# A change to a kernel

A Trainium2 kernel in Tile for eight cores. Each change is traced through the code before it is run; then its result is given, and at the end why.

## The inputs

From the reference program:

~~~python
D_MODEL = 2048
BATCH = 1
SEQ = 256
DEPTH = 2
N_A_LAYERS = max(1, DEPTH // 2)
N_B_LAYERS = DEPTH - N_A_LAYERS
D_SGU = D_MODEL
SGU_CHUNK = 128
SGU_GROUPS = 16
SGU_GROUP_DIM = D_SGU // SGU_GROUPS
HEAD_DIM = 128
N_HEADS = D_MODEL // HEAD_DIM
MOBA_BLOCK = 256
MOBA_TOPK = 3
Q_CHUNK = 8
D_FF = -(-8 * D_MODEL // (3 * 256)) * 256
EPS = 1e-6
kernel_name = "yoco_sgu_moba_hybrid"
_drawn_inputs = setup_float32
def setup_float32(seed: int = 0) -> dict:
    key = jax.random.key(0)
    ks = iter(jax.random.split(key, 32))
    f32 = jnp.float32
    nrm = lambda shape, scale: jax.random.normal(next(ks), shape, f32) * scale
    gain = lambda shape: 1.0 + 0.02 * jax.random.normal(next(ks), shape, f32)
    return {
        "x": jax.random.normal(next(ks), (BATCH, SEQ, D_MODEL), f32),
        "a_norm": gain((N_A_LAYERS, D_MODEL)),
        "a_w_in": nrm((N_A_LAYERS, D_MODEL, 2 * D_SGU), D_MODEL ** -0.5),
        "a_ln_g": gain((N_A_LAYERS, D_SGU)),
        "a_ln_b": nrm((N_A_LAYERS, D_SGU), 0.02),
        "a_w_s": nrm((N_A_LAYERS, SGU_GROUPS, SGU_CHUNK, SGU_CHUNK), SGU_CHUNK ** -0.5),
        "a_b_s": gain((N_A_LAYERS, SGU_GROUPS, SGU_CHUNK)),
        "a_w_out": nrm((N_A_LAYERS, D_SGU, D_MODEL), D_SGU ** -0.5),
        "kv_norm": gain((D_MODEL,)),
        "w_k": nrm((D_MODEL, D_MODEL), D_MODEL ** -0.5),
        "w_v": nrm((D_MODEL, D_MODEL), D_MODEL ** -0.5),
        "k_norm": gain((HEAD_DIM,)),
        "b_norm": gain((N_B_LAYERS, D_MODEL)),
        "b_w_q": nrm((N_B_LAYERS, D_MODEL, D_MODEL), D_MODEL ** -0.5),
        "b_q_norm": gain((N_B_LAYERS, HEAD_DIM)),
        "b_w_o": nrm((N_B_LAYERS, D_MODEL, D_MODEL), D_MODEL ** -0.5),
        "ffn_norm": gain((DEPTH, D_MODEL)),
        "ffn_w_gate": nrm((DEPTH, D_MODEL, D_FF), D_MODEL ** -0.5),
        "ffn_w_up": nrm((DEPTH, D_MODEL, D_FF), D_MODEL ** -0.5),
        "ffn_w_down": nrm((DEPTH, D_FF, D_MODEL), D_FF ** -0.5),
    }
def setup_float32(seed=0):
    import zlib
    import numpy as np
    out = dict(_drawn_inputs(seed))
    spreads = {}
    factors = {'a_norm': 3.049,
     'a_ln_g': 7.11,
     'a_ln_b': 6.998,
     'a_b_s': 4.636,
     'kv_norm': 8.0,
     'k_norm': 8.0,
     'b_norm': 8.0,
     'b_q_norm': 8.0,
     'ffn_norm': 3.37}
    for name, (base, spread) in spreads.items():
        noise = np.random.default_rng([zlib.crc32(name.encode()), seed]).standard_normal(out[name].shape)
        drawn = base * np.exp(spread * noise) if base else spread * noise
        out[name] = __import__('jax').numpy.asarray(drawn.astype(out[name].dtype))
    for name, factor in factors.items():
        out[name] = (out[name] * factor).astype(out[name].dtype)
    return out
def setup_inputs():
    return {k: jnp.asarray(v).astype(jnp.bfloat16) for k, v in setup_float32(0).items()}
~~~

## The kernel

This version passes the check below.

~~~python
from concourse import mybir, bass, masks
CORES = ("core_a", "core_b", "hbm")
EPS = 1e-6
def input_shard_spec():
    return {
        "a_ln_g": (None, CORES),
        "a_ln_b": (None, CORES),
        "a_w_s": (None, CORES, None, None),
        "a_b_s": (None, CORES, None),
        "a_w_out": (None, None, CORES),
        "w_k": (None, CORES),
        "w_v": (None, CORES),
        "b_w_q": (None, None, CORES),
        "b_w_o": (None, None, CORES),
        "ffn_norm": (None, CORES),
        "ffn_w_gate": (None, None, CORES),
        "ffn_w_up": (None, None, CORES),
    }
def kernel(tc, ins, outs):
    nc = tc.nc
    BF, F32, HF = mybir.dt.bfloat16, mybir.dt.float32, mybir.dt.float16
    A = mybir.ActivationFunctionType
    O = mybir.AluOpType
    X = mybir.AxisListType.X
    ET = mybir.EngineType
    CH = (0, 1)
    RSQ = 2048 ** -0.5
    import contextlib
    with contextlib.ExitStack() as es:
        wp = es.enter_context(tc.sbuf_pool(name="wp", bufs=1))
        sp = es.enter_context(tc.sbuf_pool(name="sp", bufs=2))
        mm = es.enter_context(tc.psum_pool(name="mm", bufs=4))
        tr = es.enter_context(tc.psum_pool(name="tr", bufs=2))
        st = es.enter_context(tc.psum_pool(name="st", bufs=2))
        es.enter_context(tc.manual_schedule(engines={ET.PE, ET.Activation, ET.DVE, ET.Pool, ET.SP}))
        win_t = wp.tile([128, 8192], BF, name="win")
        win = win_t[:].rearrange("p (k c) -> p k c", c=512)
        wout = wp.tile([128, 16, 256], BF, name="wout")
        gu = wp.tile([128, 16, 1408], BF, name="gu")
        dn = wp.tile([128, 12288], BF, name="dn")
        qh = wp.tile([128, 12288], BF, name="qh")
        wo = wout
        qkv = qh[:].rearrange("p (k c) -> p k c", c=768)
        x_t = wp.tile([128, 6144], BF, name="x_t")
        xn0 = wp.tile([128, 2048], BF, name="xn0")
        aa_t = wp.tile([128, 4096], BF, name="aa_t")
        hg = [x_t[:, 0:6144].rearrange("p (r i s) -> p r i s", r=8, i=6), qh[:, 0:6144].rearrange("p (r i s) -> p r i s", r=8, i=6)]
        dn0 = dn[:].rearrange("p (i c) -> p i c", c=2048)
        dn1 = dn[:].rearrange("p (r i c) -> p r i c", r=8, i=6)
        ag1 = [wp.tile([128, 8, 2, 128], BF, name=f"ag1_{c}") for c in CH]
        ag2 = [wp.tile([128, 8, 2, 128], BF, name=f"ag2_{c}") for c in CH]
        ag3 = [wp.tile([128, 8, 2, 128], BF, name=f"ag3_{c}") for c in CH]
        aa = [aa_t[:, c * 2048:(c + 1) * 2048].rearrange("p (j r f) -> p j r f", j=2, r=8) for c in CH]
        part_ = [win_t[:, 4096 + c * 2048:4096 + (c + 1) * 2048].rearrange("p (j r f) -> p j r f", j=2, r=8) for c in CH]
        wf = win_t[:, 0:4096].bitcast(F32)
        su_, gl_ = [wf[:, q * 768:(q + 1) * 768].rearrange("p (i s) -> p i s", i=6) for q in range(2)]
        pe_ = wf[:, 1536:2048].rearrange("p (h k) -> p h k", h=2)
        ga = [t[:].rearrange("p r i f -> p r (i f)") for t in ag3]
        bnr = [wp.tile([128, 8, 6], F32, name=f"bnr{c}") for c in CH]
        srow = [[wp.tile([8, 128], F32, name=f"srow{k}_{c}") for c in CH] for k in range(3)]
        ident = wp.tile([128, 128], BF, name="ident")
        idf = wp.tile([128, 128], F32, name="idf")
        ones = wp.tile([128, 128], BF, name="ones")
        onesf = wp.tile([128, 128], F32, name="onesf")
        tri = wp.tile([128, 128], F32, name="tri")
        cmask = wp.tile([128, 128], BF, name="cmask")
        masks.make_identity(nc, ident[:])
        warm = gu[:, 15, 0:512]
        nc.vector.memset(warm, 1.0)
        for _ in range(14):
            wps = st.tile([128, 512], F32, name="wps", tag="st")
            nc.tensor.matmul(wps[:], lhsT=warm[:, 0:128], rhs=warm, start=True, stop=True)
        nc.vector.memset(onesf[:], 1.0)
        nc.vector.memset(ones[:], 1.0)
        shared = [qh, x_t, *ag1, *ag2, *ag3, aa_t, *bnr, *srow[0], *srow[1], *srow[2]]
        NS = 40
        cc = es.enter_context(tc.collective(replica_groups=[list(range(8))], shared_outs=[t[:] for t in shared], sems=NS))
        sems = list(cc.sems)
        def bcast(dst, src, tens, pat="R p i s -> S p R i s", kind="repeat"):
            sem = sems.pop(0)
            inc = cc.remote_dma_broadcast_einops(dst, src, remote_sem=sem, **{kind: pat})
            cc.wait_inc(sem, inc, acquire=[dst])
        masks.make_identity(nc, idf[:])
        mh = wp.tile([128, 4], F32, name="mh")
        nc.vector.memset(mh[:], -0.5)
        def rsqrt(o, i, n=1):
            nc.gpsimd.tensor_tensor(o, i, mh[:, 0:n], O.pow)
        def bcast_row(r):
            d = sp.tile([128, 128], F32, name="dg", tag="w5", bufs=3)
            nc.vector.tensor_scalar(d[:], idf[:], r, None, O.mult)
            rp = st.tile([128, 512], F32, name="rp", tag="st")
            nc.tensor.matmul(rp[:, 0:128], lhsT=onesf[:], rhs=d[:], start=True, stop=True)
            return rp
        masks.make_causal_mask(nc, cmask[:], -1e30)
        nc.gpsimd.memset(tri[:], 1.0)
        nc.gpsimd.affine_select(out=tri[:], in_=tri[:], compare_op=O.is_ge, fill=0.0, base=0, pattern=[[1, 128]], channel_multiplier=-1)
        x = ins["x"][0]
        nc.scalar.preload_act_table(A.Gelu_apprx_tanh)
        xn = [xn0[:], x_t[:, 0:2048]]
        for h in range(2):
            nc.sync.dma_start(out=xn[0][:, h * 1024:(h + 1) * 1024], in_=x[0:128, h * 1024:(h + 1) * 1024])
        pid = nc.sync.partition_id()
        G = wp.tile([54, 128], BF, name="G")
        rowv = lambda a: a.rearrange("(r f) -> r f", f=128)
        nc.scalar.dma_start(out=G[0:16, :], in_=rowv(ins["a_norm"][0]))
        ws = wp.tile([128, 2, 128], BF, name="ws")
        lng = wp.tile([128, 256], BF, name="lng")
        lnb = wp.tile([128, 256], BF, name="lnb")
        bsr = wp.tile([1, 256], BF, name="bsr")
        def late_loads(part):
            if part == 0:
                nc.gpsimd.dma_start(out=ws[:], in_=ins["a_w_s"][0].rearrange("g t s -> t g s"))
                nc.gpsimd.dma_start(out=G[48:52, :], in_=ins["ffn_norm"].rearrange("l (r f) -> (l r) f", f=128))
                nc.gpsimd.dma_start(out=bsr[:], in_=ins["a_b_s"][0].flatten().unsqueeze(0))
                return
            nc.gpsimd.dma_start(out=lng[:], in_=ins["a_ln_g"][0].partition_broadcast(128))
            nc.gpsimd.dma_start(out=lnb[:], in_=ins["a_ln_b"][0].partition_broadcast(128))
            nc.gpsimd.dma_start(out=G[16:32, :], in_=rowv(ins["b_norm"][0]))
            nc.gpsimd.dma_start(out=G[32:48, :], in_=rowv(ins["kv_norm"]))
            nc.gpsimd.dma_start(out=G[52:53, :], in_=rowv(ins["k_norm"]))
            nc.gpsimd.dma_start(out=G[53:54, :], in_=rowv(ins["b_q_norm"][0]))
        kview = lambda a: a.rearrange("(k p) c -> p k c", p=128)
        xown = [wp.tile([128, 256], BF, name=f"xown{c}") for c in CH]
        wlist = []
        def wd(o, i):
            d = nc.sync.dma_start(out=o, in_=i)
            if len(wlist) >= 4:
                tc.add_manual_dep(d.ins, wlist[-4].ins.name,
                                  mybir.DependencyInfo(mybir.DependencyClass.Sync, mybir.DependencyReason.DATA), reason="weight queue depth")
            wlist.append(d)
        def load_k(dst, src, step):
            for k in range(0, 16, step):
                wd(dst[:, k:k + step, :], src[:, k:k + step, :])
        wi = kview(ins["a_w_in"][0])
        for k in range(0, 16, 4):
            if k == 12:
                wd(xn[1], x[128:256, :])
            for h in range(2):
                wd(win[:, k:k + 4, h * 256:(h + 1) * 256],
                                  wi[:, k:k + 4, bass.ds(pid * 256 + h * 2048, 256)])
        for c in CH:
            wd(xown[c][:], x[c * 128:(c + 1) * 128, bass.ds(pid * 256, 256)])
        load_k(wout, kview(ins["a_w_out"][0]), 4)
        def load_gu(l):
            g, u = kview(ins["ffn_w_gate"][l]), kview(ins["ffn_w_up"][l])
            for (lo, hi), (ul, uh) in (((0, 256), (0, 320)), ((256, 704), (320, 704))):
                st_ = 4 if hi == 256 else 2
                for k in range(0, 16, st_):
                    wd(gu[:, k:k + st_, lo:hi], g[:, k:k + st_, lo:hi])
                    wd(gu[:, k:k + st_, 704 + ul:704 + uh], u[:, k:k + st_, ul:uh])
        load_gu(0)
        for i in range(6):
            n = 128 if i < 5 else 64
            for h in range(2):
                wd(dn0[0:n, i, h * 1024:(h + 1) * 1024], ins["ffn_w_down"][0][bass.ds(pid * 704 + i * 128, n), h * 1024:(h + 1) * 1024])
        for j, w in enumerate((ins["b_w_q"][0], ins["w_k"], ins["w_v"])):
            wv = kview(w)
            for k in range(0, 16, 4):
                wd(qkv[:, k:k + 4, j * 256:(j + 1) * 256], wv[:, k:k + 4, :])
        gT = wp.tile([128, 54], F32, name="gT")
        an, bn, kvn, fn, kg, qg = gT[:, 0:16], gT[:, 16:32], gT[:, 32:48], gT[:, 48:52], gT[:, 52:53], gT[:, 53:54]
        def gains(lo, hi):
            p = tr.tile([128, 1024], BF, name="gtp", tag="tr")
            nc.tensor.transpose(p[:, 0:hi], G[0:hi, :], ident[0:hi, 0:hi])
            nc.vector.tensor_copy(gT[:, lo:hi], p[:, lo:hi])
        xT, rsn, rsb, cmp_ = [None, None], [None, None], [None, None], [None, None]
        rr_ = [None, None]
        def stage0_ss(c):
            ss = sp.tile([128, 2], F32, name="ss")
            junk = ag3[c][:].rearrange("p r i s -> p (r i s)")
            nc.scalar.activation(junk[:, 0:1024], xn[c][:, 0:1024], A.Square, scale=RSQ, accum_out=ss[:, 0:1])
            nc.vector.scalar_tensor_tensor(junk[:, 1024:2048], xn[c][:, 1024:2048], 1.0 / 2048, xn[c][:, 1024:2048], O.mult, O.mult, accum_out=ss[:, 1:2])
            m = sp.tile([128, 1], F32, name="rm")
            nc.vector.scalar_tensor_tensor(m[:], ss[:, 0:1], EPS, ss[:, 1:2], O.add, O.add)
            r = sp.tile([128, 1], F32, name="rr")
            rsqrt(r[:], m[:])
            rr_[c] = r
        def stage0(c):
            r = rr_[c]
            if c == 0:
                gains(0, 16)
            db = sp.tile([128, 128], BF, name="db")
            nc.vector.tensor_scalar(db[:], ident[:], r[:], None, O.mult)
            xT[c] = x_t[:, 2048 + c * 2048:2048 + (c + 1) * 2048].bitcast(HF).rearrange("p (k s) -> p k s", k=16)
            for h in range(4):
                p = tr.tile([128, 4, 128], F32, name="xtp", tag="tr")
                for k in range(4):
                    nc.tensor.matmul(p[:, k, :], lhsT=xn[c][:, (h * 4 + k) * 128:(h * 4 + k + 1) * 128], rhs=db[:], start=True, stop=True)
                if h % 2 == 0:
                    nc.vector.tensor_tensor(xT[c][:, h * 4:h * 4 + 4, :], p[:],
                                            an[:, h * 4:h * 4 + 4].unsqueeze(2).to_broadcast([128, 4, 128]), O.mult)
                else:
                    for k in range(4):
                        nc.scalar.activation(xT[c][:, h * 4 + k, :], p[:, k, :], A.Copy, scale=an[:, h * 4 + k:h * 4 + k + 1])
            rb = sp.tile([128, 1], BF, name="rb")
            nc.vector.tensor_copy(rb[:], r[:])
            rf = sp.tile([128, 1], F32, name="rf")
            nc.vector.tensor_copy(rf[:], rb[:])
            nc.vector.reciprocal(rf[:], rf[:])
            rsn[c] = wp.tile([128, 1], F32, name=f"rsn{c}")
            nc.vector.tensor_tensor(rsn[c][:], rf[:], r[:], O.mult)
        def stage0b(c):
            rp = bcast_row(rsn[c][:])
            rsb[c] = wp.tile([128, 128], F32, name=f"rsb{c}")
            nc.vector.tensor_copy(rsb[c][:], rp[:, 0:128])
        uT, vv, xo = [None] * 2, [None] * 2, [None] * 2
        def stage1(c):
            up = mm.tile([128, 512], F32, name="up", tag="mm")
            vp = mm.tile([128, 512], F32, name="vp", tag="mm")
            for k in range(16):
                f = dict(start=k == 0, stop=k == 15)
                for m in range(2):
                    nc.tensor.matmul(up[:, m * 128:(m + 1) * 128], lhsT=win[:, k, m * 128:(m + 1) * 128], rhs=xT[c][:, k, :],
                                     start=k == 0 and m == 0, stop=k == 15 and m == 1)
                nc.tensor.matmul(vp[:, 0:256], lhsT=xT[c][:, k, :], rhs=win[:, k, 256:512], **f)
                if k == 4:
                    stage0b(c)
                if k == 10 and c == 0:
                    stage0_ss(1)
                if k % 4 == 3 and k < 15:
                    yield "pe", 1.05
            vv[c] = sp.tile([128, 256], F32, name=f"vv{c}", tag="vv")
            nc.scalar.activation(vv[c][:], vp[:, 0:256], A.Gelu_apprx_tanh, scale=rsn[c][:])
            bs = sp.tile([128, 6], F32, name="bs")
            nc.vector.bn_stats(bs[:], vv[c][:])
            bcast(bnr[c][:], bs[:], bnr[c], "R p f -> S p R f")
            ut = sp.tile([128, 256], F32, name="ut", tag="w1", bufs=2)
            nc.vector.tensor_tensor(ut[:].rearrange("p (m s) -> p m s", m=2), up[:, 0:256].rearrange("p (m s) -> p m s", m=2),
                                    rsb[c][:].unsqueeze(1).to_broadcast([128, 2, 128]), O.mult)
            uT[c] = sp.tile([128, 256], F32, name=f"uT{c}", tag="uT")
            nc.scalar.activation(uT[c][:], ut[:], A.Gelu_apprx_tanh)
            yield "pe", 1.05
            yield "lat", 3.7
            yield from stage_mix(c)
        xg = [None] * 2
        def make_xg(c, r, gain):
            xg[c] = sp.tile([128, 2, 128], F32, name=f"xg{c}", tag=f"xg{c}", bufs=1)
            for m in range(2):
                nc.vector.tensor_scalar(xg[c][:, m, :], r[:, m, :], gain[:, m:m + 1], None, O.mult)
        def own_x(c):
            p = tr.tile([128, 2, 128], BF, name="xop", tag="tr")
            for m in range(2):
                nc.tensor.transpose(p[:, m, :], xown[c][:, m * 128:(m + 1) * 128], ident[:])
            xo[c] = sp.tile([128, 2, 128], F32, name=f"xo{c}", tag=f"xr{c}")
            nc.vector.tensor_copy(xo[c][:], p[:])
            make_xg(c, xo[c], fn[:, 0:2])
        wT = wp.tile([128, 2, 128], BF, name="wT")
        def setup_ws():
            p = tr.tile([128, 2, 128], BF, name="wsp", tag="tr")
            for g in range(2):
                nc.tensor.transpose(p[:, g, :], ws[:, g, :], ident[:])
            nc.vector.tensor_tensor(wT[:], p[:], tri[:].unsqueeze(1).to_broadcast([128, 2, 128]), O.mult)
        def stage_mix(c):
            mp = mm.tile([128, 512], F32, name="mp", tag="mm")
            for g in range(2):
                nc.tensor.matmul(mp[:, g * 128:(g + 1) * 128], lhsT=ones[0:1, :], rhs=bsr[:, g * 128:(g + 1) * 128], start=g == 0, stop=False)
            ag = sp.tile([128, 2], F32, name="ag")
            nc.vector.bn_aggr(ag[:], bnr[c][:])
            rs = sp.tile([128, 1], F32, name="rs")
            nc.vector.tensor_scalar(ag[:, 1:2], ag[:, 1:2], EPS, None, O.add)
            rsqrt(rs[:], ag[:, 1:2])
            t = sp.tile([128, 256], F32, name="nt", tag="w1", bufs=2)
            nc.vector.scalar_tensor_tensor(t[:], vv[c][:], ag[:, 0:1], lng[:], O.subtract, O.mult)
            n = sp.tile([128, 256], HF, name="nn", tag="w3", bufs=3)
            nc.vector.scalar_tensor_tensor(n[:], t[:], rs[:], lnb[:], O.mult, O.add)
            yield "lat", 1.3
            for g in range(2):
                nc.tensor.matmul(mp[:, g * 128:(g + 1) * 128], lhsT=n[:, g * 128:(g + 1) * 128], rhs=wT[:, g, :], start=False, stop=g == 1)
            y = sp.tile([128, 2, 128], BF, name="y", tag="snd", bufs=4)
            nc.vector.tensor_tensor(y[:].rearrange("p g t -> p (g t)"), mp[:, 0:256], uT[c][:], O.mult)
            bcast(ag1[c][:], y[:], ag1[c])
            yield "pe", 0.2
        mb, rn = [None] * 2, [None] * 2
        def stats(c, r, srow_c, nat=False):
            yield "lat", 0.8
            sq = sp.tile([128, 2, 128], BF, name="sq", tag="w3", bufs=3)
            nc.scalar.activation(sq[:], r[:], A.Square, scale=RSQ)
            p = st.tile([128, 512], F32, name="sqp", tag="st")
            for m in range(2):
                nc.tensor.matmul(p[0:1, 0:128], lhsT=ones[:, 0:1], rhs=sq[:, m, :], start=m == 0, stop=m == 1)
            rr = sp.tile([1, 128], F32, name="srs")
            nc.vector.tensor_copy(rr[:], p[0:1, 0:128])
            bcast(srow_c[:], rr[:], srow_c, "R p f -> S (R p) f")
            yield "lat", 4.5
            p = st.tile([128, 512], F32, name="rsp", tag="st")
            nc.tensor.matmul(p[:, 0:1], lhsT=srow_c[:], rhs=onesf[0:8, 0:1], start=True, stop=True)
            m = sp.tile([128, 1], F32, name="rm")
            nc.vector.tensor_scalar(m[:], p[:, 0:1], EPS, None, O.add)
            rn[c] = sp.tile([128, 1], F32, name="rn")
            rsqrt(rn[c][:], m[:])
            if nat:
                mb[c] = sp.tile([128, 2], F32, name="mb")
                nc.vector.tensor_scalar(mb[c][:, 0:1], m[:], EPS, None, O.mult)
                nc.vector.tensor_tensor(mb[c][:, 1:2], m[:], rn[c][:], O.mult)
            yield "lat", 1.2
            rp = bcast_row(rn[c][:])
            rsb[c] = sp.tile([128, 128], F32, name="rsb_")
            nc.vector.tensor_copy(rsb[c][:], rp[:, 0:128])
            yield "pe", 0.3
            yield "set", ("rsb", c)
        xr = [None] * 2
        def stage_out(c, w, src, dst, gain, srow_c, name, res):
            pm = []
            s = sp.tile([128, 2, 128], BF, name="sx", tag="snd", bufs=4)
            for m in range(2):
                p = mm.tile([128, 512], F32, name="op", tag="mm")
                pm.append(p)
                for k in range(16):
                    nc.tensor.matmul(p[:, 0:128], lhsT=w[:, k, m * 128:(m + 1) * 128],
                                     rhs=src[:, k // 2, k % 2, :], start=k == 0, stop=k == 15)
                nc.vector.scalar_tensor_tensor(s[:, m, :], p[:, 0:128], gain[:, m:m + 1], xg[c][:, m, :], O.mult, O.add)
                if m == 0:
                    yield "pe", 1.05
            bcast(dst[:], s[:], dst)
            r = sp.tile([128, 2, 128], F32, name=f"{name}{c}", tag=f"xr{c}")
            for m in range(2):
                nc.vector.tensor_tensor(r[:, m, :], pm[m][:, 0:128], res[:, m, :], O.add)
            xr[c] = r
            yield "pe", 1.05
            yield "clear", ("rsb", c)
            yield "spawn", stats(c, r, srow_c)
        hT = [None] * 2
        def stage_gu(c, src, srow_c, l):
            h = hT[c] = sp.tile([128, 6, 128], BF, name="hT")
            su = su_
            ga_ = gl_
            def evac(i, p):
                P = 128 if i < 5 else 64
                g = sp.tile([128, 128], F32, name="sc", tag="w5", bufs=3)
                nc.vector.tensor_tensor(g[0:P, :], p[0:P, 0:128], rsb[c][0:P, :], O.mult)
                t = sp.tile([128, 128], F32, name="tt")
                nc.scalar.activation(t[0:P, :], g[0:P, :], A.Tanh, scale=0.5)
                if i < 5:
                    nc.vector.tensor_tensor(su[64:128, i, :], p[0:64, 128:256], rsb[c][0:64, :], O.mult)
                    nc.vector.tensor_tensor(su[0:64, i + 1, :], p[64:128, 128:256], rsb[c][64:128, :], O.mult)
                else:
                    nc.vector.tensor_tensor(su[0:64, 0, :], p[64:128, 0:128], rsb[c][64:128, :], O.mult)
                nc.vector.scalar_tensor_tensor(ga_[0:P, i, :], t[0:P, :], 1.0, g[0:P, :], O.add, O.mult)
                if i > 0:
                    nc.vector.scalar_tensor_tensor(h[0:P, i, :], ga_[0:P, i, :], 0.5, su[0:P, i, :], O.mult, O.mult)
                if i == 5:
                    nc.vector.scalar_tensor_tensor(h[:, 0, :], ga_[:, 0, :], 0.5, su[:, 0, :], O.mult, O.mult)
                if l == 0 and not c:
                    pass
                if l == 1 and i in (2, 4):
                    bcast(hg[c][:, :, i - 1:i + 1, :], h[:, i - 1:i + 1, :], qh)
                if l == 1 and i == 5:
                    bcast(hg[c][:, :, 0, :], h[:, 0, :], qh, "R p s -> S p R s")
                    bcast(hg[c][0:64, :, 5, :], h[0:64, 5, :], qh, "R p s -> S p R s")
            todo = []
            for i in range(6):
                if l == 0 and c == 0:
                    yield "at", (0, 23.0, 26.0, 31.0, 33.0, 35.0)[i]
                p = mm.tile([128, 512], F32, name="gp", tag="mm")
                cols = (i * 128, 768 + i * 128) if i < 5 else (640,)
                for m, lo in enumerate(cols):
                    for k in range(16):
                        nc.tensor.matmul(p[:, m * 128:(m + 1) * 128], lhsT=gu[:, k, lo:lo + 128],
                                         rhs=src[:, k // 2, k % 2, :], start=k == 0, stop=k == 15)
                todo.append((i, p))
                if ("rsb", c) in flags:
                    for a in todo:
                        evac(*a)
                    todo = []
                elif i == 1:
                    yield "pe", 2.1
                    yield "wait", ("rsb", c)
                    for a in todo:
                        evac(*a)
                    todo = []
                    continue
                yield "pe", 2.1 if i < 5 else 1.05
            assert not todo
        def stage_down0(c):
            h = hT[c]
            part = part_[c]
            for j in range(2):
                for b in range(2):
                    p = mm.tile([128, 512], F32, name="dp", tag="mm")
                    for r in range(4):
                        m = 2 * (4 * b + r) + j
                        for i in (1, 2, 3, 4, 5, 0):
                            K = 128 if i < 5 else 64
                            nc.tensor.matmul(p[:, r * 128:(r + 1) * 128], lhsT=dn0[0:K, i, m * 128:(m + 1) * 128], rhs=h[0:K, i, :],
                                             start=i == 1, stop=i == 0)
                    dst = part[:, j, 4 * b:4 * b + 4, :].rearrange("p r s -> p (r s)")
                    if b == 0:
                        nc.scalar.activation(dst, p[:], A.Copy)
                    else:
                        nc.scalar.activation(dst[:, 0:256], p[:, 0:256], A.Copy)
                        nc.vector.tensor_copy(dst[:, 256:512], p[:, 256:512])
                    if b == 1:
                        bcast(aa[c][:, j, :, :], part[:, j, :, :], aa[c], "R p S f -> S p R f", "rearrange")
                    yield "pe", 1.6
        def stage_sum0(c, dst, srow_c):
            r = sp.tile([128, 2, 128], F32, name=f"x2_{c}", tag=f"xr{c}")
            s = sp.tile([128, 2, 128], BF, name="sx", tag="snd", bufs=4)
            for j in range(2):
                red = sp.tile([128, 128], F32, name="red", tag="w5", bufs=3)
                nc.vector.tensor_reduce(red[:], aa[c][:, j, :, :].rearrange("p r s -> p s r"), X, O.add)
                nc.vector.tensor_tensor(s[:, j, :], red[:], xr[c][:, j, :], O.add)
                nc.vector.tensor_tensor(r[:, j, :], red[:], xr[c][:, j, :], O.add)
                if j == 0:
                    yield "lat", 1.6
            bcast(dst[:], s[:], dst)
            xr[c] = r
            make_xg(c, r, fn[:, 2:4])
            yield "clear", ("rsb", c)
            yield "spawn", stats(c, r, srow_c, True)
        kT = wp.tile([128, 2, 256], HF, name="kT")
        vN = wp.tile([128, 2, 256], BF, name="vN")
        qT, rq = [None] * 2, [None] * 2
        QKG = wp.tile([128, 1], F32, name="QKG")
        sk = [0]
        def scale_qkv():
            if sk[0] == 0:
                nc.vector.tensor_scalar(QKG[:], qg, kg, 128 ** -0.5, O.mult, O.mult)
            for k in range(sk[0], sk[0] + 2):
                if k < 16:
                    nc.vector.tensor_scalar(qkv[:, k, 0:256], qkv[:, k, 0:256], bn[:, k:k + 1], None, O.mult)
                    nc.vector.tensor_scalar(qkv[:, k, 256:512], qkv[:, k, 256:512], kvn[:, k:k + 1], None, O.mult)
                    nc.scalar.activation(qkv[:, k, 512:768], qkv[:, k, 512:768], A.Copy, scale=kvn[:, k:k + 1])
            sk[0] += 2
        def stage_qkv(c, src):
            yield "wait", "scaled"
            p = mm.tile([128, 4, 128], F32, name="qp", tag="mm")
            for m in range(4):
                for k in range(16):
                    nc.tensor.matmul(p[:, m, :], lhsT=qkv[:, k, m * 128:(m + 1) * 128], rhs=src[:, k // 2, k % 2, :], start=k == 0, stop=k == 15)
                if m < 3:
                    yield "pe", 1.05
            sq = sp.tile([128, 4, 128], BF, name="qsq", bufs=1)
            nc.scalar.activation(sq[:], p[:], A.Square, scale=128 ** -0.5)
            yield "pe", 1.05
            pv = mm.tile([128, 512], F32, name="pv", tag="mm")
            for k in range(16):
                nc.tensor.matmul(pv[:, 0:256], lhsT=src[:, k // 2, k % 2, :], rhs=qkv[:, k, 512:768], start=k == 0, stop=k == 15)
                if k == 7:
                    yield "pe", 1.05
            yield "pe", 1.05
            p2 = st.tile([128, 512], F32, name="qp2", tag="st")
            for m in range(4):
                nc.tensor.matmul(p2[:, m:m + 1], lhsT=sq[:, m, :], rhs=ones[:, 0:1], start=True, stop=True)
            yield "wait", ("rsb", c)
            t = sp.tile([128, 4], F32, name="qt", bufs=1)
            nc.vector.tensor_scalar(t[:], p2[:, 0:4], mb[c][:, 0:1], None, O.add)
            rq[c] = sp.tile([128, 4], F32, name="rq")
            rsqrt(rq[c][:], t[:], 4)
            ks = sp.tile([128, 2, 128], F32, name="ks", bufs=1)
            nc.scalar.activation(ks[:], p[:, 2:4, :], A.Copy, scale=QKG[:])
            qT[c] = sp.tile([128, 2, 128], HF, name="qT")
            nc.vector.tensor_tensor(qT[c][:], p[:, 0:2, :], rsb[c][:].unsqueeze(1).to_broadcast([128, 2, 128]), O.mult)
            nc.scalar.activation(vN[:, c, :], pv[:, 0:256], A.Copy, scale=rn[c][:])
            dk = sp.tile([128, 2, 128], F32, name="dk", bufs=1)
            for h in range(2):
                nc.vector.tensor_scalar(dk[:, h, :], idf[:], rq[c][:, 2 + h:3 + h], None, O.mult)
            nc.vector.tensor_scalar(rq[c][:, 0:2], rq[c][:, 0:2], mb[c][:, 1:2], None, O.mult)
            yield "lat", 1.5
            kb = st.tile([128, 512], F32, name="kb", tag="st")
            nc.tensor.matmul(kb[:, 0:256], lhsT=onesf[:], rhs=dk[:], start=True, stop=True)
            nc.vector.tensor_tensor(kT[:, :, c * 128:(c + 1) * 128], kb[:, 0:256].rearrange("p (h s) -> p h s", h=2), ks[:], O.mult)
            yield "pe", 0.5
            yield "set", ("kT", c)
            yield "lat", 0.6
        def stage_attn(c):
            nk = c + 1
            s = tr.tile([128, 2, nk * 128], F32, name="sp", tag="tr")
            for h in range(2):
                for k in range(nk):
                    d = k == c
                    nc.tensor.matmul(s[:, h, k * 128:(k + 1) * 128], lhsT=qT[c][:, h, :], rhs=kT[:, h, k * 128:(k + 1) * 128], start=True, stop=not d)
                    if d:
                        nc.tensor.matmul(s[:, h, k * 128:(k + 1) * 128], lhsT=ident[:], rhs=cmask[:], start=False, stop=True)
            nm = sp.tile([128, 2], F32, name="nm")
            nc.vector.tensor_reduce(nm[:], s[:], X, O.max, negate=True)
            nc.vector.tensor_tensor(nm[:], nm[:], rq[c][:, 0:2], O.mult)
            pe = pe_
            rs = sp.tile([128, 2], F32, name="rsum")
            for h in range(2):
                nc.scalar.activation(pe[:, h, 0:nk * 128], s[:, h, :], A.Exp, bias=nm[:, h:h + 1], scale=rq[c][:, h:h + 1], accum_out=rs[:, h:h + 1])
            ri = sp.tile([128, 2], F32, name="ri")
            nc.vector.reciprocal(ri[:], rs[:])
            pb = sp.tile([128, 2, 256], BF, name="pb", bufs=1)
            for h in range(2):
                nc.vector.tensor_scalar(pb[:, h, 0:nk * 128], pe[:, h, 0:nk * 128], ri[:, h:h + 1], None, O.mult)
            yield "lat", 2.2
            pp = tr.tile([128, 2, nk, 128], BF, name="pp", tag="tr")
            for h in range(2):
                for k in range(nk):
                    nc.tensor.transpose(pp[:, h, k, :], pb[:, h, k * 128:(k + 1) * 128], ident[:])
            pT = sp.tile([128, 2, nk, 128], BF, name=f"pT{c}", bufs=1)
            nc.vector.tensor_copy(pT[:], pp[:])
            yield "lat", 0.6
            o = tr.tile([128, 512], F32, name="ov", tag="tr")
            for h in range(2):
                for k in range(nk):
                    nc.tensor.matmul(o[:, h * 128:(h + 1) * 128], lhsT=vN[:, k, h * 128:(h + 1) * 128], rhs=pT[:, h, k, :], start=k == 0, stop=k == nk - 1)
            ob = sp.tile([128, 2, 128], BF, name="ob", tag="snd", bufs=4)
            nc.vector.tensor_copy(ob[:].rearrange("p g t -> p (g t)"), o[:, 0:256])
            bcast(ag1[c][:], ob[:], ag1[c])
            yield "pe", 0.3
        x3n = [None] * 2
        def x3nat(c, r):
            p = tr.tile([128, 512], F32, name="x3p", tag="tr")
            for m in range(2):
                nc.tensor.transpose(p[:, m * 128:(m + 1) * 128], r[:, m, :], idf[:])
            x3n[c] = sp.tile([128, 256], F32, name=f"x3n{c}", tag="vv")
            nc.scalar.activation(x3n[c][:], p[:, 0:256], A.Copy)
        def stage_down1(c):
            p = mm.tile([128, 512], F32, name="fp", tag="mm")
            for i in (1, 2, 3, 4, 0, 5):
                K = 128 if i < 5 else 64
                for r in range(8):
                    nc.tensor.matmul(p[:, 0:256], lhsT=hg[c][0:K, r, i, :], rhs=dn1[0:K, r, i, :], start=i == 1 and r == 0, stop=i == 5 and r == 7)
                yield "pe", 1.05
            f = sp.tile([128, 256], BF, name="fin", tag="snd", bufs=4)
            nc.vector.tensor_tensor(f[:], p[:, 0:256], x3n[c][:], O.add)
            bcast(ga[c], f[:], ga[c], "R p f -> S p R f")
            nc.sync.dma_start(out=outs[0][0][c * 128:(c + 1) * 128, :], in_=ga[c].rearrange("p r f -> p (r f)"))
        flags = set()
        def weave(threads):
            now, live = 0.0, []
            for pr, g in enumerate(threads):
                live.append([0.0, pr, g, None])
            while live:
                ok = [t for t in live if t[3] is None or t[3] in flags]
                assert ok, "weave: every thread waits"
                rdy = [t for t in ok if t[0] <= now + 0.15]
                if not rdy:
                    now = min(t[0] for t in ok)
                    continue
                t = min(rdy, key=lambda t: t[1])
                t[3] = None
                try:
                    what, v = next(t[2])
                except StopIteration:
                    live.remove(t)
                    continue
                if what == "pe":
                    now += v
                    t[0] = now
                elif what == "lat":
                    t[0] = now + v
                elif what == "at":
                    t[0] = max(now, v)
                elif what == "set":
                    flags.add(v)
                elif what == "clear":
                    flags.discard(v)
                elif what == "wait":
                    t[3] = v
                elif what == "spawn":
                    live.append([now, t[1] - 10, v, None])
        LAG = 3.3
        def chain(c):
            if c == 0:
                yield "at", 6.5
            yield from stage1(c)
            if c == 0:
                yield "set", "s1"
            yield "lat", LAG
            if c == 1:
                nc.scalar.preload_act_table(A.Tanh)
            yield from stage_out(c, wout, ag1[c], ag2[c], fn[:, 0:2], srow[0][c], "x1_", xo[c])
            if c == 1:
                load_k(wo, kview(ins["b_w_o"][0]), 4)
            yield "lat", LAG
            yield from stage_gu(c, ag2[c], srow[0][c], 0)
            yield "set", ("gu0", c)
            if c == 1:
                load_gu(1)
            yield "lat", 1.0
            yield "at", 45.0
            yield from stage_down0(c)
            if c == 1:
                dd = ins["ffn_w_down"][1]
                for r in range(8):
                    wd(dn1[:, r, 0:5, :], dd[r * 704:r * 704 + 640, bass.ds(pid * 256, 256)].rearrange("(i p) c -> p i c", p=128))
                    wd(dn1[0:64, r, 5, :], dd[r * 704 + 640:r * 704 + 704, bass.ds(pid * 256, 256)])
            yield "lat", 1.8
            yield from stage_sum0(c, ag3[c], srow[1][c])
            yield "lat", LAG
            yield from stage_qkv(c, ag3[c])
            yield "wait", ("kT", 0)
            yield from stage_attn(c)
            yield "lat", LAG
            yield from stage_out(c, wo, ag1[c], ag2[c], fn[:, 2:4], srow[2][c], "x3_", xr[c])
            yield "lat", LAG
            yield from stage_gu(c, ag2[c], srow[2][c], 1)
            x3nat(c, xr[c])
            yield "lat", LAG
            yield from stage_down1(c)
        late_loads(0)
        stage0_ss(0)
        late_loads(1)
        stage0(0)
        def chainB():
            yield "at", 10.7
            stage0(1)
            yield "pe", 1.2
            yield from chain(1)
        def side():
            yield "at", 12.0
            gains(16, 54)
            setup_ws()
            own_x(0)
            own_x(1)
            yield "pe", 0.4
        def scaler():
            yield "at", 49.0
            for _ in range(8):
                scale_qkv()
                yield "lat", 0.9
            yield "set", "scaled"
        weave([chain(0), chainB(), side(), scaler()])
~~~

## The check

Each version is built for the chip and then run in the instruction-level simulator with its race detector on. The run must end, and the outputs must be finite and agree with the reference within bounds. A version can fail by a data race, a semaphore race, a deadlock, NaN or inf, wrong values, a read of memory that it has not written, or a refusal by the build. The simulator fills memory that was never written with NaN and refuses most reads of bytes that still belong to an earlier tile. Tile gives a tile its slot at its first write; tiles of one tag take their slots in the order in which the code first writes them, while other ready work may be reordered; a deadlock over slots is found when the kernel is built.

## Change 1, to the kernel above

~~~diff
--- before.py
+++ after.py
@@ -292,7 +292,7 @@
                 mb[c] = sp.tile([128, 2], F32, name="mb")
                 nc.vector.tensor_scalar(mb[c][:, 0:1], m[:], EPS, None, O.mult)
                 nc.vector.tensor_tensor(mb[c][:, 1:2], m[:], rn[c][:], O.mult)
-            yield "lat", 1.2
+            yield "lat", 1.5
             rp = bcast_row(rn[c][:])
             rsb[c] = sp.tile([128, 128], F32, name="rsb_")
             nc.vector.tensor_copy(rsb[c][:], rp[:, 0:128])
@@ -322,6 +322,7 @@
         hT = [None] * 2
         def stage_gu(c, src, srow_c, l):
             h = hT[c] = sp.tile([128, 6, 128], BF, name="hT")
+            nc.gpsimd.memset(h[64:128, 5, :], 0.0)
             su = su_
             ga_ = gl_
             def evac(i, p):
@@ -346,7 +347,7 @@
                     bcast(hg[c][:, :, i - 1:i + 1, :], h[:, i - 1:i + 1, :], qh)
                 if l == 1 and i == 5:
                     bcast(hg[c][:, :, 0, :], h[:, 0, :], qh, "R p s -> S p R s")
-                    bcast(hg[c][0:64, :, 5, :], h[0:64, 5, :], qh, "R p s -> S p R s")
+                    bcast(hg[c][:, :, 5, :], h[:, 5, :], qh, "R p s -> S p R s")
             todo = []
             for i in range(6):
                 if l == 0 and c == 0:
@@ -380,8 +381,7 @@
                     for r in range(4):
                         m = 2 * (4 * b + r) + j
                         for i in (1, 2, 3, 4, 5, 0):
-                            K = 128 if i < 5 else 64
-                            nc.tensor.matmul(p[:, r * 128:(r + 1) * 128], lhsT=dn0[0:K, i, m * 128:(m + 1) * 128], rhs=h[0:K, i, :],
+                            nc.tensor.matmul(p[:, r * 128:(r + 1) * 128], lhsT=dn0[:, i, m * 128:(m + 1) * 128], rhs=h[:, i, :],
                                              start=i == 1, stop=i == 0)
                     dst = part[:, j, 4 * b:4 * b + 4, :].rearrange("p r s -> p (r s)")
                     if b == 0:
@@ -509,9 +509,8 @@
         def stage_down1(c):
             p = mm.tile([128, 512], F32, name="fp", tag="mm")
             for i in (1, 2, 3, 4, 0, 5):
-                K = 128 if i < 5 else 64
                 for r in range(8):
-                    nc.tensor.matmul(p[:, 0:256], lhsT=hg[c][0:K, r, i, :], rhs=dn1[0:K, r, i, :], start=i == 1 and r == 0, stop=i == 5 and r == 7)
+                    nc.tensor.matmul(p[:, 0:256], lhsT=hg[c][:, r, i, :], rhs=dn1[:, r, i, :], start=i == 1 and r == 0, stop=i == 5 and r == 7)
                 yield "pe", 1.05
             f = sp.tile([128, 256], BF, name="fin", tag="snd", bufs=4)
             nc.vector.tensor_tensor(f[:], p[:, 0:256], x3n[c][:], O.add)
@@ -554,7 +553,7 @@
         LAG = 3.3
         def chain(c):
             if c == 0:
-                yield "at", 6.5
+                yield "at", 8.5
             yield from stage1(c)
             if c == 0:
                 yield "set", "s1"
@@ -570,7 +569,7 @@
             if c == 1:
                 load_gu(1)
             yield "lat", 1.0
-            yield "at", 45.0
+            yield "at", 46.5
             yield from stage_down0(c)
             if c == 1:
                 dd = ins["ffn_w_down"][1]
@@ -591,23 +590,24 @@
             yield "lat", LAG
             yield from stage_down1(c)
         late_loads(0)
+        nc.gpsimd.memset(dn0[64:128, 5, :], 0.0)
         stage0_ss(0)
         late_loads(1)
         stage0(0)
         def chainB():
-            yield "at", 10.7
+            yield "at", 12.7
             stage0(1)
-            yield "pe", 1.2
+            yield "pe", 2.4
             yield from chain(1)
         def side():
-            yield "at", 12.0
+            yield "at", 18.0
             gains(16, 54)
             setup_ws()
             own_x(0)
             own_x(1)
             yield "pe", 0.4
         def scaler():
-            yield "at", 49.0
+            yield "at", 58.0
             for _ in range(8):
                 scale_qkv()
                 yield "lat", 0.9
~~~

### Trace

**Step 1. The diff by hunk.**
- `stats`: a latency of 1.2 becomes 1.5, which affects weave order only.
- `stage_gu`: a Pool memset of `h[64:128, 5, :]` is added (sp tag `hT`, 2 slots), and becomes that tile's first write.
- `stage_gu`, l == 1: the broadcast of group 5 covers 128 partitions instead of 64. Destinations are `x_t` and `qh`; the semaphore count is unchanged.
- `stage_down0`: K is 128 for i = 5, reading `dn0[:, 5, ...]` and `h[:, 5, :]`.
- `stage_down1`: K is 128 for i = 5, reading `hg[c][:, r, 5, :]` and `dn1[:, r, 5, :]`.
- `chain(0)` starts at 8.5 instead of 6.5; the hold before `stage_down0` is 46.5.
- A Pool memset of `dn0[64:128, 5, :]` follows `late_loads(0)`.
- `chainB` starts at 12.7 with `"pe", 2.4`; `side` at 18.0; `scaler` at 58.0.

**Step 2. The pad of h.** Do any writes land on `h[64:128, 5, :]` after the memset? `evac` at i = 5 has P = 64 and writes `h[0:64, 5, :]`; the group-0 write is `h[:, 0, :]`. So the pad stays zero. Four `hT` tiles use 2 slots. The third, for l = 1 and c = 0, needs the first one's readers, the matmuls of `stage_down0(0)`, which the same chain issued earlier. There is no slot cycle. A bf16 memset on 64 partitions of SBUF keeps GpSimd away from PSUM.

**Step 3. The pad of dn.** The loads of `dn0` write `dn0[0:n, i, ...]` with n = 64 at i = 5; the memset writes partitions 64 to 127, so the bytes are disjoint and all of `dn` becomes written. For layer 1, `dn1[64:128, r, 5, :]` covers columns r*1536+1280 to r*1536+1535 of the same tile. r = 0 gives 1280 to 1535, the old `dn0` row group 0; r = 3 gives 5888 to 6143, group 2; r = 7 gives 12032 to 12287, the zeroed part of group 5. These are stale but finite weights of one tile, multiplied by the zero half of `hg`. The products are zero.

**Step 4. The wider broadcast.** `hg[c][:, :, 5, :]` is [128, 8, 128] and `h[:, 5, :]` is [128, 128], the same shapes as the group-0 broadcast above it. Could the upper 64 partitions still be in use on a receiver? A sender reaches this line after receiving `ag2[c]` from all cores, and each core sends that only after its own `stage_qkv(c)` and attention on the data path. `acquire=[dst]` names the whole new region. No new conflict shows.

**Step 5. Who writes wT before its first read?** The weave fixes the order in which code is traced, so it decides which write precedes which read. `wT` is written in one place, `nc.vector.tensor_tensor(wT[:], p[:], tri...)` in `setup_ws`, called only by `side`. It is read in `stage_mix` by `rhs=wT[:, g, :]`, after `yield "lat", 1.3`. With both start times moved, does `side` still run first? Priorities are chain(0) 0, chainB 1, side 2, scaler 3. A thread is ready if its time is at most now + 0.15, and the lowest priority number wins.

**Step 6. The weave by hand, new numbers.**
- now 0: the four threads park at 8.5, 12.7, 18.0 and 58.0.
- now 8.5: chain(0) runs k 0 to 3, `"pe", 1.05`. now 9.55: k 4 to 7. now 10.6: k 8 to 11, with `stage0_ss(1)`. now 11.65: k 12 to 15, then the yield after the gelu. now 12.7.
- now 12.7: chain(0) and chainB are both ready; chain(0) wins, yields `"lat", 3.7`, and parks at 16.4. chainB runs `stage0(1)` (`rr_[1]` was set at k = 10) and yields `"pe", 2.4`. now 15.1.
- now 15.1: chainB runs k 0 to 3 of `stage1(1)`. now 16.15. The limit is 16.30, so chain(0) at 16.4 is not ready; chainB runs k 4 to 7. now 17.2.
- now 17.2: chain(0) runs the first half of `stage_mix(0)`, yields `"lat", 1.3`, and parks at 18.5. `side` at 18.0 is past the limit 17.35. chainB runs k 8 to 11. now 18.25.
- now 18.25: the limit is 18.40, so chain(0) is not ready. chainB and `side` are both ready; chainB, priority 1, wins and runs k 12 to 15 and its tail. now 19.3.
- now 19.3: chain(0) at 18.5, chainB and `side` are ready. chain(0), priority 0, wins and emits the second half of `stage_mix(0)`: `nc.tensor.matmul(mp[...], lhsT=n[...], rhs=wT[:, g, :], ...)`.

`side` has not run once. The read of `wT` is traced before any write to it.

**Step 7. Is the same count clean with the old numbers?** chain(0) ends its matmuls at 10.7 and parks at 14.4; chainB runs `stage0(1)` to 11.9, then trips to 12.95, 14.0 and 15.05. At 15.05 chain(0) runs the first half and parks at 16.35. chainB goes to 16.10 and then parks for 3.7. At 16.10 the limit is 16.25, chain(0) is not ready, and `side` runs alone. The old order writes `wT` before the read, so the model of the weave agrees with the passing code. The later `"at", 18.0` and the longer 2.4 removed that gap.

**Step 8. What the machine does with that read.** No dependency can tie the matmul to a write that is traced later, and no other line writes `wT`. `wT` is a bufs=1 tile with no earlier contents, so its slot has not even been given by a first write. The matmul in PE order comes before the transposes of `setup_ws`. The access itself is one of never-written memory; any NaN would only follow from it.

**Step 9. Remaining places, briefly.** After the mix, chain(0) yields 0.2 (now 19.5), sets `s1` and parks for LAG; chainB parks for 3.7, then `side` runs, so `xo[0]`, `xg[0]` and `fn` exist before `stage_out(0)`. `scaler` at 58.0 is guarded by `yield "wait", "scaled"`. Neither yields an earlier fault.

**Step 10. Weighing.** The zero padding holds on every count made. The moved `side` thread is a certain fault on the fixed trace order: in the first `stage_mix(0)` the matmul uses `wT` before `setup_ws` has written it. The forecast is a refused read of unwritten memory; NaN reaching the outputs ranks behind it as a consequence.

Verdict before the run: it reads memory that it has not written, or goes out of bounds (chance of passing: 4 in 100).

### Result

The version read memory that it had not written, or went out of bounds.

~~~text
concourse.bass_interp.WorkerFailure: Worker process crashed during simulation: 1 (exit code 1), 2 (exit code 1), 3 (exit code 1), 4 (exit code 1), 5 (exit code 1), 6 (exit code 1), 7 (exit code 1), 8 (exit code 1)
Worker 1 raised RuntimeError: Attempt to read data for sbuf tensor wT_266 (id: 43) accessed memory that's uninitialized
(The other workers' errors are in this exception's `raised`, and on stderr.)
~~~

## Trying a fix

Step 6 already found this fault: worker 1's "sbuf tensor wT_266 (id: 43) accessed memory that's uninitialized" is the `rhs=wT[:, g, :]` read traced at 19.3, before `side` has run. Lowering `"at", 18.0` alone to 12.0 leaves `side` starved, so here a flag is used to order writer before reader.

~~~diff
--- before.py
+++ after.py
@@ -265,4 +265,5 @@
             nc.vector.scalar_tensor_tensor(n[:], t[:], rs[:], lnb[:], O.mult, O.add)
             yield "lat", 1.3
+            yield "wait", "ws"
             for g in range(2):
                 nc.tensor.matmul(mp[:, g * 128:(g + 1) * 128], lhsT=n[:, g * 128:(g + 1) * 128], rhs=wT[:, g, :], start=False, stop=g == 1)
@@ -606,4 +607,5 @@
             own_x(0)
             own_x(1)
+            yield "set", "ws"
             yield "pe", 0.4
         def scaler():
~~~

At 19.3 chain(0) waits on the flag, chainB parks, `side` writes `wT` and sets it, then the mix matmuls are traced. `side` waits on nothing, so the weave cannot stall. Each chain holds at most two unread `mm` tiles, four in all, and `gu(0)` still finishes before `gu(1)` uses `su_`. The zero pads are written before their reads. The remaining risk is a slot or remote order hidden behind the early stop. Chance of passing: 86 in 100.

The patched version passed the check.

The run confirms the missing order: with the flag, the patched version passed with padding, wider broadcast and moved times kept (it was not run on a chip). The patch cures the fault. It gives up the freedom to trace the mix matmuls before `own_x`, since the flag is set after `own_x(1)`. No run tested the hunks singly. `rr_[1]`, set at k == 10 and read by `stage0(1)`, still rests on times alone and could take a flag.

## Why change 1 failed

The rule comes from the code: `weave` fixes the order in which instructions are traced, and a read traced before its only write can depend on nothing. Before the change, a gap in the clock protected these lines: at 16.10 `chainB` parked for 3.7 and only `side` was left ready, while the read was due at 16.35. A chip would be harmed (not run): the Trainium skill's TensorE page says MATMULs start and complete in program order, so the mix would use leftover SBUF bytes before the transposes that feed `wT` even ran.

The trace in hindsight. Steps 6 and 8 decided it, and the clock values recount correctly up to 19.3.

Step 7 is false in part: "The later `"at", 18.0` and the longer 2.4 removed that gap". The 2.4 alone removes it. With `side` still at 12.0, the steps at 12.7, 15.1, 16.15, 17.2 and 18.25 all go to `chain(0)` or `chainB`, so `side` still misses the read at 19.3. With 18.0 but 1.2 kept, `chainB` would park at 18.1 while `chain(0)` waits for 18.35, and `side` would run in between.

The result settles the missing write. The patched version keeps the padding, the wider broadcast and K of 128, which supports steps 2 to 4 in the simulator.

To carry over. When a weave's start times or `"pe"` durations change, replay the clock with priorities and check that each once-only setup, here `setup_ws` for `wT`, is still traced before its first reader; a low-priority thread may find no gap even when its start time has passed.
